# A change to a kernel

A Trainium2 kernel in raw Bass. Each change is traced through the code before it is run; then its result is given, and at the end why.

## The inputs

From the reference program:

~~~python
D_MODEL = 1024
BATCH = 1
SEQ = 1024
DEPTH = 1
RET_HEADS = 4
RET_DK = 64
RET_DV = 128
RET_QK = RET_HEADS * RET_DK
RET_V = RET_HEADS * RET_DV
CHUNK = 128
FOX_HEADS = 8
FOX_DH = 64
FOX_W = FOX_HEADS * FOX_DH
Q_BLOCK = 128
D_FF = -(-8 * D_MODEL // (3 * 256)) * 256
ROPE_BASE = 10000.0
EPS = 1e-6
IN_SIZES = (RET_QK, RET_QK, RET_V, RET_V, FOX_W, FOX_W, FOX_W, FOX_HEADS, D_MODEL, D_MODEL)
IN_COLS = sum(IN_SIZES)
ROPE_THETA = 10000.0
RMS_EPS = 1e-6
NEG_INF = -1e30
MLA_HEADS = 8
MLA_Q_RANK = 256
MLA_KV_RANK = 128
MLA_NOPE_DIM = 64
MLA_ROPE_DIM = 32
MLA_V_DIM = 64
MLA_QK_DIM = MLA_NOPE_DIM + MLA_ROPE_DIM
MLA_WIDTH = MLA_HEADS * MLA_V_DIM
DIL_CONFIGS = ((128, 1), (512, 4), (2048, 16))
DIL_GROUPS = len(DIL_CONFIGS)
DIL_HEADS_PER_GROUP = 8
DIL_HEAD_DIM = 64
DIL_HEADS = DIL_GROUPS * DIL_HEADS_PER_GROUP
DIL_QKV_WIDTH = DIL_HEADS * DIL_HEAD_DIM
DIL_WIDTH = DIL_HEADS_PER_GROUP * DIL_HEAD_DIM
IN_WIDTH = sum(IN_SPLITS)
def setup_inputs(seed=0):
    out = dict(first_inputs(seed))
    for name, value in second_inputs(seed + 1).items():
        if name != "x":
            out[name + "_2"] = value
    return out
def setup_inputs(seed=0):
    import zlib
    import numpy as np
    out = dict(_drawn_inputs(seed))
    spreads = {}
    factors = {'g_mix': 3.223,
     'g_ret_norm': 8.0,
     'g_fox_q': 8.0,
     'g_fox_k': 8.0,
     'g_ffn': 4.223,
     'attn_norm_g_2': 8.0,
     'b_gate_2': 22.437,
     'mla_q_norm_g_2': 8.0,
     'mla_kv_norm_g_2': 8.0,
     'final_norm_g_2': 2.669}
    for name, (base, spread) in spreads.items():
        noise = np.random.default_rng([zlib.crc32(name.encode()), seed]).standard_normal(out[name].shape)
        drawn = base * np.exp(spread * noise) if base else spread * noise
        out[name] = __import__('jax').numpy.asarray(drawn.astype(out[name].dtype))
    for name, factor in factors.items():
        out[name] = (out[name] * factor).astype(out[name].dtype)
    return out
~~~

## The kernel

This version passes the check below. Parts that the changes do not touch are left out, as marked.

~~~python
from contextlib import ExitStack
import numpy as np
import concourse.bass as bass
from concourse import mybir
F32 = mybir.dt.float32
F32R = mybir.dt.float32r
I32 = mybir.dt.int32
ACT = mybir.ActivationFunctionType
ALU = mybir.AluOpType
AX = mybir.AxisListType.X
P = 128
S = 1024
D = 1024
NT = S // P
# ... lines 15 to 130 left out
        elif what in ("v0", "v1"):
# ... lines 132 to 180 left out
    def did(self, ins, step):
        assert self.steps[self.n % self.per] == step, (step, self.steps[self.n % self.per])
        self.n += 1
        ins.then_inc(self.sem, 1)
    def wait(self, eng, step, i=0):
        eng.wait_ge(self.sem, self.at(step, i))
    def wait_before(self, eng, step, i=0):
        eng.wait_ge(self.sem, self.at(step, i) - self.per)
def flat(*parts):
    out = []
    for x in parts:
        out += [x] if isinstance(x, str) else list(x)
    return out
def build_two_blocks(nc, x, g_mix, b_forget, g_ret, g_fq, g_fk, g_ffn, pos, g_attn, b_gate,
                     g_mq, g_mkv, g_final, consts, stream, out, stop=None, dbg=None):
    root = ExitStack()
    with root:
# ... lines 198 to 209 left out
        ps = root.enter_context(nc.psum_tensor("ps", [P, 8, HALF], F32))
# ... lines 211 to 304 left out
        def feature_step(pe, u, k, bank, line, step, halves=(0, 1)):
# ... lines 306 to 316 left out
        def feature_block(pe, u, bank, line, step, after=None):
# ... lines 318 to 511 left out
        class Retention:
            LEAD = 2
            def __init__(self, scope):
                self.Z = sb("ret_z", [P, NT, HALF], F32, scope)
                self.Vh = sb("ret_vh", [P, NT, HALF], F32R, scope)
                self.Vl = sb("ret_vl", [P, NT, HALF], F32R, scope)
# ... lines 518 to 542 left out
                self.a = Line(sem("ret_act"), flat(
                    [f"z{t}" for t in ts], [f"vh{t}" for t in ts], "qkh0", "k2h0",
                    *[flat(f"sh{c}", [f"sg{c // 2}.0", f"sg{c // 2}.1"] if c % 2 else [], [f"qkh{c + 1}", f"k2h{c + 1}"] if c < last else [],
                           square(c - 1) if c else [], f"sth{c}" if c < last else [], f"o{c}") for c in ts], square(last)))
                self.v = Line(sem("ret_dve"), flat(
                    "a", "b", "c", "d", "o1", "o2", [f"vl{t}" for t in ts], "st0", "gam0", "gam1", "qkl0", "k2l0",
# ... lines 549 to 552 left out
                self.p = Line(sem("ret_pe"), flat(
                    [f"gz{t}" for t in ts], [f"gv{t}" for t in ts], "qk0",
# ... lines 555 to 564 left out
            def act(self, act):
# ... lines 566 to 573 left out
                for t in range(NT):
                    p.wait(act, f"gv{t}")
                    a.did(copy(self.Vh[:, t, :], ps[:, t, :]), f"vh{t}")
# ... lines 577 to 614 left out
            def dve(self, dve):
# ... lines 616 to 628 left out
                for t in range(NT):
                    a.wait(dve, f"vh{t}")
                    v.did(tt(self.Vl[:, t, :], ps[:, t, :], self.Vh[:, t, :], ALU.subtract), f"vl{t}")
# ... lines 632 to 700 left out
            def pe(self, pe, u0):
# ... lines 702 to 704 left out
                gemm_tokens(pe, k8, HALF, u0 + 8, lambda t: a.wait(pe, f"z{t}"), p, [f"gv{t}" for t in range(NT)])
# ... lines 706 to 708 left out
                vv = dict(h=self.Vh, l=self.Vl)
# ... lines 710 to 725 left out
                v.wait(pe, f"vl{NT - 1}")
# ... lines 727 to 784 left out
        class Streamed:
            HEADS, PROJ, MAX, OUT, LEAD, RING = 8, 2, 4, 6, 1, 2
            MAXIMA_FIRST = False
            def __init__(self, name, branch, units, start, scale, first, prep):
# ... lines 789 to 799 left out
                for s in self.slots:
# ... lines 801 to 811 left out
                    for line, names in zip((steps_a, steps_v, steps_p), prep(s)):
# ... lines 813 to 846 left out
            def alloc(self, scope):
                n = self.name
                self.Vh = sb(n + "_vh", [P, NT, self.HEADS, 65], F32R, scope)
                self.Vl = sb(n + "_vl", [P, NT, self.HEADS, 64], F32R, scope)
# ... lines 851 to 927 left out
            def pe(self, pe, u0):
# ... lines 929 to 936 left out
                        a.wait(pe, f"row{n}")
                        self.scores_first(pe, n)
                    pairs = self.score_pairs(n // 2, slice(P * kt.kt, P * kt.kt + P), slice(u.q0 + kt.at, u.q0 + HALF))
                    for q, (m, r) in enumerate(pairs):
                        ins = nc.tensor.matmul(self.scores(g), m, r, start=q == 0, stop=q == len(pairs) - 1)
                    if kt.mask is not None:
                        ins = nc.tensor.matmul(ps[:, g % self.RING, kt.at:kt.at + P], identr[:], kt.mask, start=False, stop=True, skip_group_check=True)
                    p.did(ins, f"st{g}")
                def second(s):
                    n, j = self.tiles[s]
                    u, kt, h = self.units[n], self.units[n].tiles[j], n // 2
                    if j == 0:
                        if n >= 2:
                            v.wait(pe, f"on{n - 2}")
                        else:
                            self.out_first(pe, n)
                    v.wait(pe, f"lo{s}")
                    final = j == len(u.tiles) - 1
                    hi, lo = self.PTh[:, s % self.RING, kt.at:HALF], self.PTl[:, s % self.RING, kt.at:HALF]
                    o = self.OUT + n % 2
                    nc.tensor.matmul(ps[0:65, o, kt.at:HALF], self.Vh[:, kt.kt, h, :], hi, start=j == 0, stop=False)
                    nc.tensor.matmul(ps[0:64, o, kt.at:HALF], self.Vl[:, kt.kt, h, :], hi, start=False, stop=False)
                    p.did(nc.tensor.matmul(ps[0:65, o, kt.at:HALF], self.Vh[:, kt.kt, h, :], lo, start=False, stop=final), f"pv{s}")
                for s in self.slots:
                    g = s + self.LEAD
                    late = 0 <= g < G and self.waits_for_row(g)
                    if 0 <= g < G and not late:
                        scores(g)
                    if 0 <= s < G:
                        second(s)
                    if late:
                        scores(g)
                    self.pe_prep(pe, s, u0)
                    for m, (n, t) in enumerate(self.maxima_at(s)):
                        u = self.units[n]
                        keys, mask = u.maxima[t]
                        if m == 0:
                            self.max_free(pe, f"mx{n}.{t}")
                        if n % 2 == 0 and t == 0:
                            self.max_operands(pe, n // 2)
                        for col in range(0, keys, HALF):
                            w, (bank, at) = min(HALF, keys - col), self.max_place(n, t)
                            bank += self.MAX + col // HALF
                            q, k = self.max_pair(n // 2, slice(u.q0 + P * t, u.q0 + P * t + P), slice(col, col + w))
                            ins = nc.tensor.matmul(ps[:, bank, at:at + w], q, k, start=True, stop=True)
                            if mask is not None and col + w == keys:
                                ins = nc.tensor.matmul(ps[:, bank, at + w - P:at + w], identr[:], mask, start=False, stop=True, skip_group_check=True)
                        p.did(ins, f"mx{n}.{t}")
                    for n in self.rows_at(s):
                        self.max_free(pe, f"r{n}")
                        for t in range(4):
                            ins = nc.tensor.matmul(ps[0:1, self.MAX, P * t:P * t + P], self.nm[:, n, t:t + 1], identr[:], start=True, stop=True)
                        p.did(ins, f"r{n}")
                    for n in self.ended(s - 2):
                        a.wait(pe, f"ev{n}")
                        for c in range(4):
                            ins = nc.tensor.transpose(ps[:, self.OUT + n % 2, c:c + 1], self.OS[64:65, n % 2, P * c:P * c + P], ident[64:65, 64:65])
                        p.did(ins, f"lt{n}")
                    for n in self.ended(s - 3):
                        v.wait(pe, f"rc{n}")
                        for c in range(4):
                            ins = nc.tensor.transpose(ps[0:64, self.OUT + n % 2, P * c:P * c + P], self.rinv[:, n % 2, c:c + 1].to_broadcast([P, 64]), ident[:])
                        p.did(ins, f"bc{n}")
        class Fox(Streamed):
            MX_AT, ROW_AT, NEWTON = ((-7, -6, -5, -4), (-1, -1, -1, 0)), (-2, 4), 3
            V_BANKS = (0, 1, 6, 7)
            STEPS = (2, 0, 1, 2, 2, 2, 2, 1, 1, 1, 2)
            def __init__(self, scope):
                ts = range(NT)
                self.causal_t = sb("fox_causal_t", [P, P], F32R, scope)
                units = [self.unit(qb) for qb in (1, 0)]
                self.V_ORDER = (2, 3, 0, 1, 4, 5, 6, 7)
                def prep(s):
                    at = lambda step, d: [f"{step}.{h}" for h in self.at(d, s)]
                    one = lambda slot, *steps: list(steps) if s == slot else []
                    return (flat(at("x", -13), at("sq", -12), one(-10, "ch"), one(-9, "w0", "w1"), at("e", -9), one(-8, "w2", "w3"),
                                 at("c", -8), one(-8, "ct0", "ct1"), at("qh", -7), at("kh", -6)),
                            flat(one(-12, *[f"carry{t}" for t in range(1, NT)], "cum", "nc"), at("sel", -12),
                                 *[at(x, -11) for x in flat("s", "half", "y0", *[[f"sq{j}", f"hf{j}", f"y{j + 1}"] for j in range(self.NEWTON)], "r")],
                                 at("mul", -10), one(-9, "cc0", "cc1"), one(-9, "wl0", "wl1"), one(-8, "wl2", "wl3"), at("ql", -3), at("kl", -2)),
# ... lines 1017 to 1024 stand in the diff
                self.X, self.SQ = sb("fox_x", [P, S], F32, scope), sb("fox_sq", [P, S], F32, scope)
                self.lf = sb("fox_lf", [P, 4, 64], F32, scope)
                self.carry = sb("fox_carry", [P, 64], F32, scope)
                self.bf = sb("fox_bf", [P, 8], F32, scope)
                self.ch = sb("fox_ch", [P, 64], F32R, scope)
                self.cc = sb("fox_cc", [P, NT, 8, 2], F32, scope)
                self.gcol = sb("fox_gcol", [P, 1], F32, scope)
                self.blk = sb("fox_blk", [P, 2], F32, scope)
                self.sel = sb("fox_sel", [P, 8], F32, scope)
                self.nw = sb("fox_nw", [P, 4, 16], F32, scope)
                self.loaded, self.causal_set, self.fixed = sem("fox_loaded"), sem("fox_causal_set"), sem("fox_fixed")
            def unit(self, qb):
                tiles = [KeyTile(k, max(0, P * (k - 4 * qb)), self.causal_t[:] if k >= 4 * qb else None) for k in range(4 * qb + 4)]
                return Unit(0, HALF * qb, HALF, tiles, [(P * (4 * qb + t + 1), causal_r[:]) for t in range(4)])
            def row(self, h, cols):
                return self.E[96:97, h % 2, cols]
            def score_pairs(self, h, keys, cols):
                b = h % 2
                return ((self.F[:, b, keys], self.G[:, b, cols]), (self.C[0:97, b, keys], self.E[0:97, b, cols]))
            def max_pair(self, h, q, k):
                return self.E[0:80, h % 2, q], self.C[0:80, h % 2, k]
            def projected(self):
                return ps[:, self.PROJ:self.PROJ + 2, :].rearrange("p a b -> p (a b)")
            def v_pair(self, T, b):
                return T[:, 2 * b:2 * b + 2, 4:8, 0:64]
            def v_bank(self, b):
                return ps[:, self.V_BANKS[b], :].rearrange("p (t h d) -> p t h d", t=2, h=4)
            def max_guests(self, s):
                one = lambda slot, *use: [use] if s == slot else []
                return (one(-13, "v", "tot", "cum") + [("v", f"sum.{h}", f"s.{h}") for h in self.at(-11, s)]
                        + [("v", f"spread.{h}", f"mul.{h}") for h in self.at(-10, s)] + one(-8, "a", "ct", "ct1"))
            def max_place(self, n, t):
                return ((0, 0), (0, P), (1, 0), (0, 0))[t] if n % 2 else (0, 0)
            def spread_out(self):
                return ps[:, self.MAX:self.MAX + 2, :].rearrange("p a b -> p (a b)")
            def act_first(self, act):
                a, v, p = self.a, self.v, self.p
                act.dma_start(self.bf[:], b_forget[0].partition_broadcast(P)).then_inc(self.loaded, 16)
                for half, g in ((0, g_fq), (1, g_fk)):
                    act.dma_start(self.gcol[64 * half:64 * half + 64, :], g.rearrange("a p -> p a"), allow_slow_non_contiguous=True).then_inc(self.loaded, 16)
                act.dma_start(self.sel[:], const("sel")).then_inc(self.loaded, 16)
                act.dma_start(self.SQ[:, 0:P], const("causal_t")).then_inc(self.loaded, 16)
# ... lines 1067 to 1075 stand in the diff
                a.wait(act, "e")
                a.did(nc.scalar.activation(self.lf[:, 2, :], self.lf[:, 2, :], ACT.Ln, bias=1.0), "ln")
                act.wait_ge(self.causal_set, 1)
            def act_prep(self, act, s):
                a, v, p = self.a, self.v, self.p
                copy = lambda out, x: nc.scalar.activation(out, x, ACT.Copy)
                for h in self.at(-13, s):
                    p.wait(act, f"g.{h}")
                    if h:
                        v.wait(act, f"kl.{h - 1}")
                    a.did(copy(self.X[:], self.projected()), f"x.{h}")
                for h in self.at(-12, s):
                    a.wait(act, f"x.{h}")
                    if h:
                        p.wait(act, f"spread.{h - 1}")
                    a.did(nc.scalar.activation(self.SQ[:], self.X[:], ACT.Square), f"sq.{h}")
                if s == -10:
                    v.wait(act, "nc")
                    a.did(copy(self.ch[:], self.lf[:, 0, :]), "ch")
                if s == -9:
                    p.wait(act, "gw")
                    for b in (0, 1):
                        a.did(copy(self.v_pair(self.Vh, b), self.v_bank(b)), f"w{b}")
                for h in self.at(-9, s):
                    v.wait(act, f"mul.{h}")
                    if h >= 2:
                        p.wait(act, f"st{self.per * h - 13}")
                    a.did(copy(self.E[0:64, h % 2, :], self.X[0:64, :]), f"e.{h}")
                if s == -8:
                    for b in (2, 3):
                        a.did(copy(self.v_pair(self.Vh, b), self.v_bank(b)), f"w{b}")
                for h in self.at(-8, s):
                    a.did(copy(self.C[0:64, h % 2, :], self.X[64:128, :]), f"c.{h}")
                if s == -8:
                    p.wait(act, "ct")
                    for b in range(2):
                        a.did(copy(self.C[64:80, b, :], ps[0:16, self.MAX:self.MAX + 2, :].rearrange("p a b -> p (a b)")), f"ct{b}")
                for h in self.at(-7, s):
                    a.did(copy(self.G[0:64, h % 2, :], self.X[0:64, :]), f"qh.{h}")
                for h in self.at(-6, s):
                    a.did(copy(self.F[64:128, h % 2, :], self.X[64:128, :]), f"kh.{h}")
# ... lines 1117 to 1122 stand in the diff
                    nc.vector.memset(to, x).then_inc(self.fixed, 1)
                dve.wait_ge(self.fixed, 7)
                nc.vector.memset(self.C[96:97, :, :].bitcast(F32), 1.0).then_inc(self.fixed, 1)
# ... lines 1126 to 1131 stand in the diff
                v.wait(dve, "y")
                v.did(ts(lf[:, 0, :], lf[:, 1, :], -1.0, None, ALU.mult), "ny")
# ... lines 1134 to 1142 stand in the diff
                v.did(nc.vector.memset(self.carry[:, 0:8], 0.0), "carry0")
            def dve_prep(self, dve, s):
                a, v, p = self.a, self.v, self.p
                tt, ts = nc.vector.tensor_tensor, nc.vector.tensor_scalar
                if s == -12:
                    p.wait(dve, "tot")
                    for t in range(1, NT):
                        v.wait(dve, f"carry{t - 1}")
                        v.did(tt(self.carry[:, 8 * t:8 * t + 8], self.carry[:, 8 * t - 8:8 * t], ps[:, self.MAX, 56 + 8 * t:64 + 8 * t], ALU.add), f"carry{t}")
                    v.wait(dve, f"carry{NT - 1}")
                    v.did(tt(self.lf[:, 2, :], self.carry[:], ps[:, self.MAX, 0:64], ALU.add), "cum")
                    v.wait(dve, "cum")
                    v.did(ts(self.lf[:, 0, :], self.lf[:, 2, :], -1.0, None, ALU.mult), "nc")
                var, seed, y, t = (self.nw[:, j, :] for j in range(4))
                stt = nc.vector.scalar_tensor_tensor
                def newton(j, h):
                    v.wait(dve, f"y{j}.{h}")
                    v.did(tt(t, y, y, ALU.mult), f"sq{j}.{h}")
                    v.wait(dve, f"sq{j}.{h}")
                    v.did(stt(t, t, -0.5, var, ALU.mult, ALU.mult), f"hf{j}.{h}")
                    v.wait(dve, f"hf{j}.{h}")
                    v.did(stt(y, t, 1.5, y, ALU.add, ALU.mult), f"y{j + 1}.{h}")
                for h in self.at(-12, s):
                    if h >= 2:
                        p.wait(dve, f"st{self.per * h - 13}")
                    v.did(nc.vector.tensor_copy(self.E[64:80, h % 2, :], self.sel[64:80, h:h + 1].to_broadcast([16, S])), f"sel.{h}")
                for h in self.at(-11, s):
                    p.wait(dve, f"sum.{h}")
                    v.did(ts(var, ps[:, self.MAX, 0:16], EPS, None, ALU.add), f"s.{h}")
                    v.wait(dve, f"s.{h}")
                    v.did(ts(seed.bitcast(I32), var.bitcast(I32), 1, None, ALU.logical_shift_right), f"half.{h}")
                    v.wait(dve, f"half.{h}")
                    v.did(ts(y.bitcast(I32), seed.bitcast(I32), -1, 1597463007, ALU.mult, ALU.add), f"y0.{h}")
                    for j in range(self.NEWTON):
                        newton(j, h)
                    v.wait(dve, f"y{self.NEWTON}.{h}")
                    v.did(nc.vector.tensor_copy(self.SQ[:].rearrange("p (a b) -> p a b", b=64), y.unsqueeze(2).to_broadcast([P, 16, 64])), f"r.{h}")
                for h in self.at(-10, s):
                    p.wait(dve, f"spread.{h}")
                    v.did(nc.vector.scalar_tensor_tensor(self.X[:], self.X[:], self.gcol[:, 0:1], self.spread_out(), ALU.mult, ALU.mult), f"mul.{h}")
                if s == -9:
                    a.wait(dve, "ch")
                    x = lambda T: T.rearrange("p (t h) -> p t h", h=8)
                    v.did(nc.vector.tensor_copy(self.cc[:, :, :, 0], x(self.ch[:].bitcast(F32))), "cc0")
                    v.did(tt(self.cc[:, :, :, 1], x(self.lf[:, 0, :]), x(self.ch[:].bitcast(F32)), ALU.subtract), "cc1")
                for slot, banks in ((-9, (0, 1)), (-8, (2, 3))):
                    for b in banks if s == slot else ():
                        a.wait(dve, f"w{b}")
                        v.did(tt(self.v_pair(self.Vl, b), self.v_bank(b), self.v_pair(self.Vh, b), ALU.subtract), f"wl{b}")
                for h in self.at(-3, s):
                    a.wait(dve, f"qh.{h}")
                    v.did(tt(self.G[64:128, h % 2, :], self.X[0:64, :], self.G[0:64, h % 2, :], ALU.subtract), f"ql.{h}")
                for h in self.at(-2, s):
                    a.wait(dve, f"kh.{h}")
                    v.did(tt(self.F[0:64, h % 2, :], self.X[64:128, :], self.F[64:128, h % 2, :], ALU.subtract), f"kl.{h}")
            def pe_first(self, pe, u0):
                gemm_tokens(pe, [[(k, 0)] for k in range(KT)], 264, u0, lambda t: ret.v.wait(pe, f"ot{t // 4}.{t % 4}"), self.p, [f"gv{t}" for t in range(NT)])
                pe.wait_ge(self.causal_set, 1)
                pe.wait_ge(self.fixed, 8)
            def project(self, pe, s, u0):
                a, v, p = self.a, self.v, self.p
                for h in range(self.HEADS):
                    o = s - (-9 if h == 1 else self.per * h - 24)
                    steps = (2,) * 8 if h == 1 else self.STEPS
                    if 0 <= o < len(steps):
                        for n in range(sum(steps[:o]), sum(steps[:o + 1])):
                            if n == 0:
                                if h:
# ... lines 1211 to 1216 stand in the diff
                self.project(pe, s, u0)
                if s == -13:
                    self.max_free(pe, "tot")
                    p.did(nc.tensor.matmul(ps[:, self.MAX, 0:64], upper, self.lf[:, 1, :], start=True, stop=True), "cum")
                    p.did(nc.tensor.matmul(ps[:, self.MAX, 64:128], ones, self.lf[:, 1, :], start=True, stop=True), "tot")
                for h in self.at(-11, s):
                    self.max_free(pe, f"sum.{h}")
                    a.wait(pe, f"sq.{h}")
                    for t in range(NT):
                        ins = nc.tensor.matmul(ps[:, self.MAX, 2 * t:2 * t + 2], self.SQ[:, P * t:P * t + P], self.blk[:], start=True, stop=True)
                    p.did(ins, f"sum.{h}")
                for h in self.at(-10, s):
                    self.max_free(pe, f"spread.{h}")
                    v.wait(pe, f"r.{h}")
                    for t in range(NT):
                        ins = nc.tensor.transpose(ps[:, self.MAX + t // 4, P * (t % 4):P * (t % 4) + P], self.SQ[:, P * t:P * t + P], ident[:])
                    p.did(ins, f"spread.{h}")
                if -13 <= s <= -10:
                    j = s + 13
                    use_unit(pe, u0 + 10 + j)
                    for k in (2 * j, 2 * j + 1):
                        c = 256 * (k % 2)
                        for t in range(NT):
                            for q, (x, w) in enumerate(((hth, wh), (hth, wl), (htl, wh))):
                                ins = nc.tensor.matmul(ps[:, self.V_BANKS[t // 2], 256 * (t % 2):256 * (t % 2) + 256], x[:, k, P * t:P * t + P], w[:, j % 2, c:c + 256],
                                                       start=k == 0 and q == 0 and t % 2 == 0, stop=k == KT - 1 and q == 2, skip_group_check=True)
                                if k % 2 == 0 and t == 0 and q == 0:
                                    ins.then_inc(begun, 1)
                    if j == 3:
                        p.did(ins, "gw")
                if s == -8:
                    self.max_free(pe, "ct")
                    v.wait(pe, "cc1")
                    for t in range(NT):
                        ins = nc.tensor.transpose(ps[0:16, self.MAX + t // 4, P * (t % 4):P * (t % 4) + P], self.cc[:, t].rearrange("p h c -> p (h c)"), ident[:])
                    p.did(ins, "ct")
            def max_first(self, pe):
                self.v.wait(pe, "ls")
            def max_operands(self, pe, h):
                self.a.wait(pe, f"c.{h}")
                self.v.wait(pe, f"sel.{h}")
            def scores_first(self, pe, n):
                if n == 0:
                    self.v.wait(pe, "wl3")
                if n % 2 == 0:
                    self.v.wait(pe, f"kl.{n // 2}")
            def out_first(self, pe, n):
                self.v.wait(pe, "wl3")
        class Merge:
            ORDER = ("g1a", "s2x2", "s1x1", "s3x3", "g2c", "s4d", "u2x4")
            BANK = dict(g1a=0, s2x2=1, s1x1=2, s3x3=1, g2c=0, s4d=2, u2x4=1)
            RAW = dict(g1a=0, g2c=1, u2x4=3)
            SUM = dict(s1x1=0, s2x2=1, s3x3=2, s4d=3)
            PAIRS = KT - LEAD
            def __init__(self, name, scope, branches, bias, blocks, begins):
                self.name, self.bias, self.br, self.blocks, self.begins = name, bias, branches, blocks, begins
                with ExitStack() as over:
                    self.W = sb(name + "_raw", [P, 2, 4, HALF], F32, over)
                    self.Wh = sb(name + "_wh", [P, 7, HALF], F32R, over)
                    sb(name + "_pad0", [P, HALF], F32, over)
                    self.sums = sb(name + "_sums", [P, 4, HALF], F32, over)
                    self.fx, self.Xh, self.Xl = {}, {}, {}
                    def low_of(x):
                        with ExitStack() as full:
                            self.fx[x] = sb(f"{name}_{x}", [P, 4, HALF], F32, full)[:]
                        self.Xl[x] = sb(f"{name}_{x}l", [P, 4, HALF], F32R, over)
                    low_of("x3")
                    self.Wl = sb(name + "_wl", [P, 7, HALF], F32R, over)
                    sb(name + "_pad1", [P, HALF], F32, over)
                    for x in ("x2", "x1"):
                        self.Xh[x] = sb(f"{name}_{x}h", [P, 4, HALF], F32R, over)
                        low_of(x)
                    sb(name + "_gates", [P, 4 * S], F32, over)
                    self.c1 = sb(name + "_c1", [P, HALF], F32, over)
                    self.u = sb(name + "_u", [P, HALF], F32, over)
                    sb(name + "_pad2", [P, 16], F32, over)
                    self.Xh["x3"] = sb(f"{name}_x3h", [P, 4, HALF], F32R, over)
                self.OTh = sb(name + "_oth", [P, 8, S], F32R, scope)
                self.OTl = sb(name + "_otl", [P, 8, S], F32R, scope)
                self.M = sb(name + "_m", [P, KT, S], F32, scope)
# ... lines 1297 to 1461 left out
                def tt(out, x, y, step, op=ALU.subtract):
                    v.did(nc.vector.tensor_tensor(out, x, y, op), step)
# ... lines 1464 to 1828 left out
                def tt(out, x, y, step, op=ALU.subtract):
                    v.did(nc.vector.tensor_tensor(out, x, y, op), step)
# ... lines 1831 to 2820 left out
        class Latents(Streamed):
# ... lines 2822 to 2824 left out
            def __init__(self, scope, lat, ahead):
                self.lat, self.ahead = lat, ahead
                units = [Unit(0, HALF * qb, HALF, [KeyTile(k, 0) for k in range(NT)], [(S, None)] * 4) for qb in range(2)]
                def prep(s):
# ... lines 2829 to 2838 left out
                super().__init__("mla", 2, units, -7, MLA_SCALE, first, prep)
# ... lines 2840 to 2883 left out
            def values_high(self, act, j):
                self.p.wait(act, f"v{j}")
                for b in range(4):
                    self.a.did(nc.scalar.activation(self.v_pair(self.Vh, j, b), self.v_made(j, b), ACT.Copy), f"w{j}.{b}")
# ... lines 2888 to 2928 left out
            def dve_first(self, dve):
# ... lines 2930 to 2934 left out
                nc.vector.memset(self.Vh[:, :, :, 64].bitcast(F32), 1.0).then_inc(self.fixed, 1)
# ... lines 2936 to 2946 left out
            def values_low(self, dve, j):
                for b in range(4):
                    self.a.wait(dve, f"w{j}.{b}")
                    self.v.did(nc.vector.tensor_tensor(self.v_pair(self.Vl, j, b), self.v_made(j, b), self.v_pair(self.Vh, j, b), ALU.subtract), f"wl{j}.{b}")
# ... lines 2951 to 3092 left out
        class Dilated:
            HEADS, SLOTS, RING, LEAD = 8, 10, (2, 3, 0), 2
            PAIRS0 = ((0, 7), (1, 2), (3, 4), (5, 6))
            def __init__(self, scope):
# ... lines 3097 to 3102 left out
                self.Vh = sb("dil_vh", [P, 24, 2, 65], F32R, scope)
                self.Vl = sb("dil_vl", [P, 24, 2, 64], F32R, scope)
# ... lines 3105 to 3125 left out
                def prep_a(s):
                    return flat(thirds(s, 0, "vh"), split(s, 0, first + rest), f"x{s}.1", split(s, 1, first), f"x{s}.2", split(s, 1, rest), thirds(s, 1, "vh"),
                                split(s, 2, first + rest), f"sz{s}", f"row{s}", f"rw{s}", f"table{s}")
                def prep_v(s):
                    one = lambda g: [f"t2{s}.{g}", f"add{s}.{g}"]
                    norm = lambda w: [f"{w}{s - 1}"] if s else []
                    return flat(thirds(s, 0, "vl"), one(0), norm("rc"), f"ql{s}.0", f"kl{s}.0", norm("on"), f"t1{s}.1", one(1),
                                f"t1{s}.2", [f"mx{s}.{m}" for m in maxima[:4]], f"nr{s}", one(2), f"nc{s}", f"ql{s}.1", f"kl{s}.1", thirds(s, 1, "vl"),
                                [f"mx{s}.{m}" for m in maxima[4:]], f"mn{s}", f"ql{s}.2", [f"gt{s}"] if s < 7 else [])
                def between(s, n):
                    return flat({2: f"r2{s}", 3: f"kl{s}.2", 6: thirds(s, 2, "vl"), 7: [f"t1{s + 1}.0"] if s < 7 else []}.get(n, []))
                def gated(s):
                    return [f"mx{s}.{m}" for m in maxima[:4]] + [f"cl{s}", f"z{s}"]
                self.a = Line(sem("dil_act"), flat(
                    [f"zv1.{t}" for t in range(NT)], [f"tab{b}" for b in range(4)],
                    [f"zv2.{t}" for t in range(NT)], "x0.0", prep_a(0),
                    *[flat([f"x{s + 1}.0"] if s < 7 else [], *[[f"hi{s}.{n}", f"p{s}.{n}"] + (thirds(s, 2, "vh") if n == 5 else []) for n in N], f"ev{s}",
# ... lines 3143 to 3223 left out
            def act(self, act):
# ... lines 3225 to 3239 left out
                for g in (1, 2):
                    for t in range(NT):
                        p.wait(act, f"gv{g}.{t}")
# ... lines 3243 to 3272 left out
                def v_load(s, q):
                    if s % 2 == 0:
                        if q:
                            v.wait(act, f"vl{s // 2}.{q - 1}")
# ... lines 3277 to 3279 left out
                def v_high(s, q):
                    if s % 2 == 0:
# ... lines 3282 to 3284 left out
                        a.did(nc.scalar.activation(self.Vh[:, 8 * q:8 * q + 8, :, 0:64],
                                                   self.sz[:].rearrange("p (k h d) -> p k h d", k=8, h=2), ACT.Copy), f"vh{s // 2}.{q}")
                def prepare(s):
# ... lines 3288 to 3293 left out
                    elif self.gates_there(s):
                        v.wait(act, f"vl{s // 2}.2")
# ... lines 3296 to 3306 left out
                    if s % 2 == 0 or s == 7:
                        v.wait(act, f"vl{s // 2}.{2 if s == 7 else 1}")
# ... lines 3309 to 3353 left out
            def dve(self, dve):
# ... lines 3355 to 3360 left out
                nc.vector.memset(self.Vh[:, :, :, 64].bitcast(F32), 1.0).then_inc(self.fixed, 1)
# ... lines 3362 to 3399 left out
                def v_low(s, q):
                    if s % 2 == 0:
                        a.wait(dve, f"vh{s // 2}.{q}")
                        v.did(tt(self.Vl[:, 8 * q:8 * q + 8, :, :], self.sz[:].rearrange("p (k h d) -> p k h d", k=8, h=2),
                                 self.Vh[:, 8 * q:8 * q + 8, :, 0:64], ALU.subtract), f"vl{s // 2}.{q}")
# ... lines 3405 to 3413 left out
                def prepare(s):
# ... lines 3415 to 3444 left out
                    v.did(tt(self.nm[:, 0:8], self.nm[:, 0:8], self.nc[:], ALU.min), f"mn{s}")
# ... lines 3446 to 3490 left out
            def pe(self, pe, u0, fill):
                a, v, p = self.a, self.v, self.p
                k8 = [[(k, 0)] for k in range(KT)]
                gv = lambda j: [f"gv{j}.{t}" for t in range(NT)]
                gemm_tokens(pe, k8, HALF, u0, lambda t: None, p, gv(1), made=1)
# ... lines 3496 to 3502 left out
                gemm_tokens(pe, k8, HALF, u0 + 8, lambda t: a.wait(pe, f"tab{t}" if t < 4 else f"zv1.{t}"), p, gv(2))
# ... lines 3504 to 3539 left out
                def maxima(s, k):
# ... lines 3541 to 3554 left out
                    v.wait(pe, f"mn{s}")
# ... lines 3556 to 3587 left out
                def second(s, n):
                    sl, hh = self.slots[n], s % 2
                    v.wait(pe, f"lo{s}.{n}")
                    for tile, at in sl.tiles:
                        k = self.v_tile(sl.g, tile)
                        vh, vl = self.Vh[:, k, hh, :], self.Vl[:, k, hh, :]
                        parts = self.pieces(sl.g, tile, at)
                        hi, lo = self.PTh[:, n % 3, :], self.PTl[:, n % 3, :]
                        for out, cols, first in parts:
                            nc.tensor.matmul(out(65), vh, cols(hi), start=first, stop=True, skip_group_check=True)
                        for out, cols, first in parts:
                            nc.tensor.matmul(out(64), vl, cols(hi), start=False, stop=True, skip_group_check=True)
                        for out, cols, first in parts:
                            ins = nc.tensor.matmul(out(65), vh, cols(lo), start=False, stop=True, skip_group_check=True)
# ... lines 3602 to 3615 left out
                for s in range(self.HEADS):
# ... lines 3617 to 3629 left out
                    if s % 2 == 0:
                        v.wait(pe, f"vl{s // 2}.1")
                    for n in range(self.SLOTS):
                        if n == 8 and s % 2 == 0:
                            v.wait(pe, f"vl{s // 2}.2")
# ... lines 3635 to 3836 left out
~~~

## The check

Each version is built for the chip and then run in the instruction-level simulator with its race detector on. The run must end, and the outputs must be finite and agree with the reference within bounds. A version can fail by a data race, a semaphore race, a deadlock, NaN or inf, wrong values, a read of memory that it has not written, or a refusal by the build. The simulator fills memory that was never written with NaN and refuses most reads of bytes that still belong to an earlier tile.

## Change 1, to the kernel above

~~~diff
--- before.py
+++ after.py
@@ -1017,8 +1017,8 @@
                             flat([f"g.{h}" for h in range(self.HEADS) if s == (-2 if h == 1 else self.per * h - 14)],
                                  one(-13, "cum", "tot"), at("sum", -11), at("spread", -10), one(-10, "gw"), one(-8, "ct")))
                 super().__init__("fox", 1, units, -24, 1.0,
-                                 (flat("f", [f"vh{t}" for t in self.V_ORDER], "e", "ln"),
-                                  flat("gq", "y", "ny", "ab", "mn", [f"vl{t}" for t in self.V_ORDER], "ls", "carry0"), [f"gv{t}" for t in ts]), prep)
+                                 (flat([f"vh{t}" for t in self.V_ORDER[0:2]], "f", [f"vh{t}" for t in self.V_ORDER[2:]], "e", "ln"),
+                                  flat("gq", [f"vl{t}" for t in self.V_ORDER[0:2]], "y", "ny", "ab", "mn", [f"vl{t}" for t in self.V_ORDER[2:]], "ls", "carry0"), [f"gv{t}" for t in ts]), prep)
                 self.alloc(scope)
                 f = lambda name: sb("fox_" + name, [P, 2, S], F32R, scope)
                 self.E, self.C, self.F, self.G = f("e"), f("c"), f("f"), f("g")
@@ -1067,9 +1067,13 @@
                 act.wait_ge(self.loaded, 80)
                 nc.scalar.activation(self.causal_t[:], self.SQ[:, 0:P], ACT.Copy).then_inc(self.causal_set, 1)
                 act.wait_ge(self.fixed, 8)
-                p.wait(act, f"gv{NT - 1}")
-                a.did(nc.scalar.activation(self.lf[:, 0, :].rearrange("p (t h) -> p t h", h=8), ps[:, :, 256:264], ACT.Copy), "f")
                 for t in self.V_ORDER:
+                    if t == self.V_ORDER[0]:
+                        p.wait(act, f"gv{max(self.V_ORDER[0:2])}")
+                    elif t == self.V_ORDER[2]:
+                        p.wait(act, f"gv{NT - 1}")
+                        v.wait(act, f"vl{self.V_ORDER[1]}")
+                        a.did(nc.scalar.activation(self.lf[:, 0, :].rearrange("p (t h) -> p t h", h=8), ps[:, :, 256:264], ACT.Copy), "f")
                     a.did(nc.scalar.activation(self.Vh[:, t, 0:4, 0:64], ps[:, t, 0:256].rearrange("p (h d) -> p h d", h=4), ACT.Copy), f"vh{t}")
                 v.wait(act, "ab")
                 a.did(nc.scalar.activation(self.lf[:, 2, :], self.lf[:, 2, :], ACT.Exp, scale=-1.0), "e")
@@ -1117,6 +1121,10 @@
             def dve_first(self, dve):
                 a, v, p = self.a, self.v, self.p
                 tt, ts = nc.vector.tensor_tensor, nc.vector.tensor_scalar
+                def first_low(tiles):
+                    for t in tiles:
+                        a.wait(dve, f"vh{t}")
+                        v.did(tt(self.Vl[:, t, 0:4, :], ps[:, t, 0:256].rearrange("p (h d) -> p h d", h=4), self.Vh[:, t, 0:4, 0:64], ALU.subtract), f"vl{t}")
                 for n, (to, x) in enumerate(((self.E[64:97, :, :].bitcast(F32), 0.0), (self.C[64:97, :, :].bitcast(F32), 0.0),
                                              (self.Vh[:, :, :, 64].bitcast(F32), 1.0), (self.blk[0:64, 0:1], 1.0 / 64), (self.blk[64:128, 0:1], 0.0),
                                              (self.blk[0:64, 1:2], 0.0), (self.blk[64:128, 1:2], 1.0 / 64))):
@@ -1126,6 +1134,7 @@
                 dve.wait_ge(self.loaded, 80)
                 v.did(ts(self.gcol[0:64, :], self.gcol[0:64, :], QSCALE, None, ALU.mult), "gq")
                 lf = self.lf
+                first_low(self.V_ORDER[0:2])
                 a.wait(dve, "f")
                 v.did(tt(lf[:, 1, :].rearrange("p (t h) -> p t h", h=8), lf[:, 0, :].rearrange("p (t h) -> p t h", h=8),
                          self.bf[:].unsqueeze(1).to_broadcast([P, NT, 8]), ALU.add), "y")
@@ -1134,9 +1143,7 @@
                 v.wait(dve, "ny")
                 v.did(tt(lf[:, 2, :], lf[:, 1, :], lf[:, 0, :], ALU.max), "ab")
                 v.did(ts(lf[:, 3, :], lf[:, 1, :], 0.0, None, ALU.min), "mn")
-                for t in self.V_ORDER:
-                    a.wait(dve, f"vh{t}")
-                    v.did(tt(self.Vl[:, t, 0:4, :], ps[:, t, 0:256].rearrange("p (h d) -> p h d", h=4), self.Vh[:, t, 0:4, 0:64], ALU.subtract), f"vl{t}")
+                first_low(self.V_ORDER[2:])
                 a.wait(dve, "ln")
                 v.wait(dve, "mn")
                 v.did(tt(lf[:, 1, :], lf[:, 3, :], lf[:, 2, :], ALU.subtract), "ls")
@@ -1211,6 +1218,7 @@
                                     a.wait(pe, f"x.{h - 1}")
                                 else:
                                     v.wait(pe, "vl3")
+                                    a.wait(pe, "f")
                             feature_step(pe, u0 + (12 + 2 * h if h else 8), n // 2, self.PROJ, p, f"g.{h}", (n % 2,))
             def pe_prep(self, pe, s, u0):
                 a, v, p = self.a, self.v, self.p
~~~

### Trace

1. Inventory, in the diff's order.
- Step lists: on the Act line "f" moves from first to third, after `vh2` and `vh3`. On the DVE line `vl2`, `vl3` move between "gq" and "y".
- `act_first`: the opening wait becomes `gv3`. Waits on `gv7` and `vl3` now stand before the "f" copy, which reads `ps[:, :, 256:264]` in all eight banks.
- `dve_first`: a helper `first_low` writes `self.Vl[:, t, 0:4, :]` from bank t and `self.Vh`.
- It is called for tiles 2 and 3 before `a.wait(dve, "f")`.
- It is called for tiles 0, 1, 4 to 7 in place of the old loop.
- `project`: PE gains `a.wait(pe, "f")` after `v.wait(pe, "vl3")`.

2. Do the emitted steps match the lists, given the assertion in `did`? `V_ORDER` is (2,3,0,1,4,5,6,7). Act trip 1 (t=2) takes the first branch, waits `gv3` and emits `vh2`. Trip 2 (t=3) matches no branch and emits `vh3`. Trip 3 (t=0) equals `V_ORDER[2]` and emits `f`, then `vh0`. The last trip emits `vh7`; then come `e`, `ln`. The list reads vh2, vh3, f, vh0, vh1, vh4 to vh7, e, ln. On DVE the emissions are gq, vl2, vl3, y, ny, ab, mn, vl0, vl1, vl4 to vl7, ls, carry0, again the listed order. With one increment per step, `vh2`, `vh3`, `f` are Act counts 1, 2, 3, and `gq`, `vl2`, `vl3` are DVE counts 1, 2, 3. The counts agree.

3. Can `gv3` pass before bank 2 is complete? The branch computes `max((2, 3))`, so the wait is for `gv3`. The PE list starts gv0 to gv7 in ascending order, and the Trainium skill's tensor-engine page states that matmuls start and end in program order. Reaching `gv3` therefore covers gv2, and both banks hold their sums. The body of `gemm_tokens` is left out, but the ordered `gv` names force this order of the finishing matmuls whichever loop is outer. Tile 2 is safe to read.

4. Does a cycle of waits arise? DVE needs `vh2` (Act 1), then `vh3` (Act 2). Act needs `vl3` (DVE 3) only after issuing both. DVE then waits for `f`, which needs `gv7` and `vl3`, neither of which depends on `f`. PE issues all eight tiles in `pe_first` before the projection's new wait. PE also waits `causal_set` 1 and `fixed` 8; Act's causal copy is issued before its first `gv` wait, and DVE's eighth memset comes before `first_low`. After `f`, DVE runs y, ny, ab, mn and then low tile 0, while Act runs high tiles 0 to 7 with no wait and then waits `ab`. DVE reaches `ab` without any of those highs. The chain moves forward.

5. Can two engines meet in one bank? The Trainium skill's PSUM page says that simultaneous access by two different engines to one bank and quadrant raises a collision, reads against reads included.
- While PE writes banks 4 to 7, Act reads bank 2 then 3 and DVE reads bank 2 then 3; PE is done with both.
- Act high 3 and DVE low 2 are in banks 3 and 2.
- DVE low 3 starts after `vh3` completes.
- "f" touches all banks. `gv7` clears PE, and `vl3` clears DVE's last bank access.

6. Who could enter a bank during "f"? DVE's next PSUM access is low 0, after `a.wait(dve, "f")` and then `vh0`. PE's next write is the first `feature_step` into PROJ banks 2 and 3. The old `vl3` came after "y", hence after "f"; now `vl3` is DVE count 3 and precedes "f", so it alone would leave Act reading columns 256:264 of banks 2 and 3. The added `a.wait(pe, "f")` stands in the same branch before the write, so PE cannot start until the copy completes. Question closed by that line.

7. What about later highs and lows against PE? The head 0 projection writes banks 2 and 3 only, starting at slot -24, while Act and DVE work in banks 0, 1, 4 to 7. The first other banks are at s == -13: `self.max_free(pe, "tot")` precedes the cumulative matmul in `MAX` bank 4 and the V products in `V_BANKS` 0, 1, 6, 7. `max_first` waits "ls", emitted after `vl7`. The body of `max_free` is left out, but "tot" is the first guest and the matmul reads `lf[:, 1, :]`, which "ls" makes. Nothing in this change alters that gate; "ls" still follows every low tile.

8. Are the operands of the early lows ready, and is their memory free? `Vh` tiles 2 and 3 are written by Act, and DVE waits for each `vh` before reading. Act's early write now follows `gv3`, not `gv7`. Could retention data still be live there? `gemm_tokens` waits `ot0.3` for tile 3, not `ot1.3`. However, Act also waits `fixed` 8, whose memsets DVE issues at the start of `dve_first`, on a queue that the skill calls strict FIFO. One of these memsets already writes `Vh[..., 64]` across the region. PE reads behind the retention transposes precede `gv3` in PE order. `Vl` is written by DVE after `vh2`, so it inherits both facts. Full retention code is left out, so placement cannot be checked byte by byte; the printed gates cover the earlier write.

9. Is the forget-gate arithmetic intact? "f" writes `lf[:, 0, :]` after `gv7`. DVE computes "y" after `f`, "ny" after `y`, "ab" after `ny`. "ls" waits "ln" and "mn". Act's exponential still waits "ab", then `ln` waits `e`. None of these sources is written by the lows. `bf` and `gcol` still have `loaded` 80 ahead of them.

10. Is each new operand legal? The low subtraction has one PSUM input, one SBUF input and an SBUF output of the same [P, 4, 64] shape as the old loop. `tt`, `a`, `v` are bound before `first_low` is called. No buffer is added, so space does not change.

11. Weighing: no ordering fault appears. The riskiest new overlap is Act's eight-bank "f" read against PE's projection into banks 2 and 3, held apart by `a.wait(pe, "f")`; the DVE side is held by `v.wait(act, f"vl{self.V_ORDER[1]}")`. The remaining doubt is memory reuse in left-out lines. The forecast is a pass.

Verdict before the run: it passes the check (chance of passing: 91 in 100).

### Result

The version passed the check.

## Why change 1 passed

A near version failed with a data race:

~~~text
PsumBankConflict: PSUM bank conflict (core 0): Activation READ(ps) and the earlier DVE READ(ps) both use PSUM bank 2, partitions 0-31, and nothing orders them: the earlier instruction is DVE instruction #271 and engine Activation is only synchronized with DVE instructions through #269.
Prior Instruction I-5381 : DVE TensorTensor wait:S[fox_act]>=1 out=[dt.float32r@fox_vl_set+1024:[[4096, 128], [1, 256]]] in=[dt.float32@ps_set+1024:[[4096, 128], [1, 256]], dt.float32r@fox_vh_set+1040:[[4160, 128], [65, 4], [1, 64]]] op=AluOpType.subtract  update:S[fox_dve]++1
[cut]
~~~

From that version to this one:

~~~diff
--- before.py
+++ after.py
@@ -1073,4 +1073,5 @@
                     elif t == self.V_ORDER[2]:
                         p.wait(act, f"gv{NT - 1}")
+                        v.wait(act, f"vl{self.V_ORDER[1]}")
                         a.did(nc.scalar.activation(self.lf[:, 0, :].rearrange("p (t h) -> p t h", h=8), ps[:, :, 256:264], ACT.Copy), "f")
                     a.did(nc.scalar.activation(self.Vh[:, t, 0:4, 0:64], ps[:, t, 0:256].rearrange("p (h d) -> p h d", h=4), ACT.Copy), f"vh{t}")
~~~

The risky place is the "f" copy, which reads `ps[:, :, 256:264]`, all eight banks. Before it, `first_low(self.V_ORDER[0:2])` makes DVE read banks 2 and 3. Without `v.wait(act, f"vl{self.V_ORDER[1]}")`, Act's waits shown before the copy are on `loaded`, `fixed`, `gv3` and `gv7`, and none of them covers those subtractions.

The near version lacks just that line, and its message shows the result. DVE #271 is the tile 2 low: its output `fox_vl_set+1024` is 2 × 512 elements, and it waits `S[fox_act]>=1`, the count of `vh2`. Act was synchronized only through DVE #269. The message names no Act instruction; the "f" copy is the likely one, since the added line stands directly before it.

The restored wait asks for `vl3`, DVE count 3. `vl2` is count 2 on the same in-order queue, so both reads end first. DVE's next PSUM read waits for "f". On the other side, `a.wait(pe, "f")` keeps PE's projection out of banks 2 and 3 until the copy ends; its removal is not run.

The rule comes from the message: two engines reading one bank and partition group need an order. The Trainium skill's PSUM page agrees, counting reads against reads as collisions.

On a chip. No chip run of this version is shown, and a pass in the simulator leaves that open.

The trace in hindsight. The forecast was right. Steps 5 and 6 decided it: `vl3` clears DVE before "f", and `a.wait(pe, "f")` holds PE. Step 4 is false where it says "Act runs high tiles 0 to 7 with no wait": after "f" the highs are six tiles, 0, 1 and 4 to 7, since 2 and 3 came before it. Its conclusion stands, as DVE reaches "ab" without any of the six. The counts in step 2 match the message's `S[fox_act]>=1`. Step 7 rests on the unprinted `max_free`, and step 8 on left-out retention code and memory placement; its remark on PE reads behind the retention transposes is a guess. Step 3 relies on the unprinted `gemm_tokens`. The pass settles those doubts for the simulator only.

To carry over. When per-bank PSUM reads are moved ahead of a copy that spans all banks, check that the copying engine is ordered after the last moved read, and that the next writer of those banks is ordered after the copy, even where both engines only read.
